# A change to a kernel

A Trainium2 kernel in raw Bass. Each change is traced through the code before it is run; then its result is given, and at the end why.

## The inputs

From the reference program:

~~~python
D_MODEL = 1024
BATCH = 1
SEQ = 256
DEPTH = 2
N_MEM = 256
EPS = 1e-6
DA_HEADS = 8
DA_HEAD_DIM = 64
DA_V_DIM = 2 * DA_HEAD_DIM
DA_WIDTH = DA_HEADS * DA_V_DIM
DA_QK_COLS = DA_HEADS * 2 * DA_HEAD_DIM
DA_LAMBDA_STD = 0.1
Q_BLOCK = 128
SSM_EXPAND = 2
SSM_INNER = SSM_EXPAND * D_MODEL
SSM_HEAD_DIM = 64
SSM_HEADS = SSM_INNER // SSM_HEAD_DIM
SSM_GROUPS = 4
SSM_STATE = 128
SSM_CONV = 5
SSM_CHUNK = 128
SSM_BC_COLS = SSM_GROUPS * SSM_STATE
SSM_CONV_CH = SSM_INNER + 2 * SSM_BC_COLS
SSM_DT_COLS = 2 * SSM_HEADS
DT_MIN = 0.001
DT_MAX = 0.1
XA_HEADS = 4
XA_HEAD_DIM = D_MODEL // XA_HEADS
XA_WIDTH = XA_HEADS * XA_HEAD_DIM
N_BRANCH = 3
GATE_COLS = N_BRANCH * D_MODEL
IN_SIZES = (DA_QK_COLS, DA_QK_COLS, DA_WIDTH, SSM_INNER, SSM_CONV_CH, SSM_DT_COLS, XA_WIDTH, GATE_COLS)
IN_COLS = sum(IN_SIZES)
BRANCH_IN = DA_WIDTH + SSM_INNER + XA_WIDTH
FFN_HIDDEN = -(-8 * D_MODEL // (3 * 256)) * 256
kernel_name = "hybrid_diffattn_bimamba2_memxattn_encoder"
~~~

The reference program's inputs, by name, type and shape:

~~~text
x: float32 [1, 256, 1024]
mem: float32 [1, 256, 1024]
mix_norm_g: float32 [2, 1024]
w_in: float32 [2, 1024, 12352]
da_lambda_q1: float32 [2, 64]
da_lambda_k1: float32 [2, 64]
da_lambda_q2: float32 [2, 64]
da_lambda_k2: float32 [2, 64]
da_subln_g: float32 [2, 128]
ssm_conv_w: float32 [2, 5, 3072]
ssm_conv_b: float32 [2, 3072]
ssm_dt_bias: float32 [2, 2, 32]
ssm_A_log: float32 [2, 2, 32]
ssm_D: float32 [2, 32]
ssm_norm_g: float32 [2, 2048]
mem_norm_g: float32 [2, 1024]
w_mem_kv: float32 [2, 1024, 2048]
w_branch: float32 [2, 4096, 1024]
w_out: float32 [2, 1024, 1024]
ffn_norm_g: float32 [2, 1024]
w_ffn_in: float32 [2, 1024, 5632]
w_ffn_out: float32 [2, 2816, 1024]
final_norm_g: float32 [1024]
~~~

## The kernel

This version passes the check below. Parts that the changes do not touch are left out, as marked.

~~~python
import math
from contextlib import ExitStack
import concourse.bass as bass
from concourse import mybir
# ... lines 5 to 10 stand in the diff
P = 128
D = 1024
T = 256
NT = T // P
KT = D // P
DEPTH = 2
EPS = 1e-6
HEADS, HALF = 8, 4
DH = 64
XH = 4
SH, SG = 32, 4
HPG = SH // SG
# ... lines 23 to 34 left out
LOOKAHEAD = 3
UT = 2
UC = 512
# ... lines 38 to 60 left out
UNITS = sum(x[2] for x in GROUPS)
# ... lines 62 to 68 left out
def layer_plan():
    after = {}
    def put(u, *step):
        after.setdefault(u, []).append(step)
# ... lines 73 to 75 left out
    for b in range(4):
        put(8 + b, "norm_turn", b)
    u = FIRST_UNIT[GI["q", 0]]
    for h in range(XH):
        put(u + 1 + 3 * h, "xa_scores", h)
# ... lines 81 to 86 stand in the diff
        put(at, "da_scores", h)
        put(at + 2, "da_combine", h)
        put(at + 3 + (h >= HALF), "da_turn", h)
        put(at + 4 + (h >= HALF), "da_values", h)
    put(u + 15, "da_norm", 0)
# ... lines 92 to 99 left out
        put(u + 4 * b + 5, "conv", 2 * b + 1)
        put(u + 4 * b + 6, "conv_silu", b)
        if b < INNER // P // 4:
            put(u + 4 * b + 9, "xs_turn", 2 * b)
            put(u + 4 * b + 10, "xs_turn", 2 * b + 1)
# ... lines 105 to 112 stand in the diff
            put(at, "off", q // 4 - 1)
# ... lines 114 to 127 stand in the diff
                put(at + 1, "ssm_norm", q // 32)
        if q in (23, 24, 27, 28):
            put(at, "ssm_out", (23, 24, 27, 28).index(q))
    for r in range(4):
        put(at + 3 + r, "ssm_out", 4 + r)
# ... lines 133 to 142 left out
        put(u + 8 + 2 * b, "mem_turn", b)
        put(u + 9 + 2 * b, "mem_split", b)
    return after
AFTER = layer_plan()
def pool_splits(u):
# ... lines 148 to 154 stand in the diff
          side_uses):
    ctx = ExitStack()
    with ctx:
        def sb(name, cols, dtype=F32):
            return ctx.enter_context(nc.sbuf_tensor(name, [P, cols], dtype))
        def sem(name):
            return ctx.enter_context(nc.semaphore(name))
        xN_t = sb("xN", NT * D)
        hH_t, hL_t = sb("hH", KT * T, F32R), sb("hL", KT * T, F32R)
        actH_t, actL_t = sb("actH", 32 * T, F32R), sb("actL", 32 * T, F32R)
        raw_t = sb("w_raw", RING * UT * UC)
        wH_t, wL_t = sb("wH", RING * UT * UC, F32R), sb("wL", RING * UT * UC, F32R)
        regA, regB, scr = sb("regA", 6144), sb("regB", 6144), sb("scr", 6400)
        dts = sb("dts", 5 * P)
        aH_t, aL_t = sb("aH", P, F32R), sb("aL", P, F32R)
        par, lp = sb("par", 3 * P), sb("lp", 192)
# ... lines 171 to 177 stand in the diff
            return ap.rearrange("p (a b) -> p a b", a=n)
        xN = v3(xN_t[:, :], NT)
        hH, hL = v3(hH_t[:, :], KT), v3(hL_t[:, :], KT)
        actH, actL = v3(actH_t[:, :], 32), v3(actL_t[:, :], 32)
# ... lines 182 to 186 left out
        BT, CT, xsN = v3(regA[:, 0:1024], SG), v3(regA[:, 1024:2048], SG), v3(regA[:, 2048:6144], NT)
        memN, mtmp = v3(regA[:, 0:2048], NT), regA[:, 2048:4096]
        prm, hN = v3(regB[:, 2048:2432], 3), v3(regB[:, 4096:6144], NT)
        qT = [v3(regB[:, 3072 * i:3072 * i + 1024], HALF) for i in range(2)]
        kT = [v3(regB[:, 3072 * i + 1024:3072 * i + 2048], HALF) for i in range(2)]
        vN = [v3(regB[:, 3072 * i + 2048:3072 * i + 3072], NT) for i in range(2)]
        zN, mrg = v3(regB[:, 0:4096], NT), v3(regB[:, 4096:6144], NT)
        rdiag, rstd = v3(regB[:, 2048:2304], NT), regB[:, 2304:2560]
        squares = [regB[:, UC * i:UC * (i + 1)] for i in range(2 * NT)]
        sc = [scr[:, 1024 * i:1024 * (i + 1)] for i in range(2)]
        attT = v3(scr[:, 2048:2560], NT)
# ... lines 198 to 215 stand in the diff
        p_mix, p_ffn, p_ssm = lp[:, 152:160], lp[:, 160:168], lp[:, 168:184]
        p_sub, p_nlam = lp[:, 184:185], lp[:, 185:186]
        r_dtb, r_A, r_D = lrow[:, 0:64], lrow[:, 64:128], lrow[:, 128:160]
        eps = small[:, 0:1]
# ... lines 220 to 230 left out
        PS = [ctx.enter_context(nc.psum_tensor(f"PS{i}", [P, 1024], F32)) for i in range(2)]
        S = [ctx.enter_context(nc.psum_tensor(f"S{i}", [P, 512], F32)) for i in range(4)]
        par_in, row_in, x_in, stored = (sem(n) for n in ("par_in", "row_in", "x_in", "stored"))
        mem_in = [sem(f"mem_in{t}") for t in range(NT)]
        raw_in = [sem(f"raw_in{s}") for s in range(RING)]
        h_done = [sem(f"h_done{s}") for s in range(RING)]
        l_done = [sem(f"l_done{s}") for s in range(RING)]
        unit_used = [sem(f"unit_used{s}") for s in range(RING)]
        psum_free = [sem(f"psum_free{i}") for i in range(2)]
        side_free = [sem(f"side_free{i}") for i in range(4)]
        tri_ready, ident_ready, ones_ready = sem("tri_ready"), sem("ident_ready"), sem("ones_ready")
        par_turned, lam_sum, lam_exp = (sem(n) for n in ("par_turned", "lam_sum", "lam_exp"))
        mem_scaled, mem_turned, mem_g, mem_h, mem_ready, mem_std = (sem(n) for n in (
            "mem_scaled", "mem_turned", "mem_g", "mem_h", "mem_ready", "mem_std"))
        x_half = sem("x_half")
        sq_done, sum_done, std_done, hn_done, h_turned, hh_done, h_ready = (sem("norm_" + n) for n in (
            "sq", "sum", "std", "scaled", "turned", "h", "ready"))
        f_turned, f_high, f_ready, f_sq, f_sum, f_std, f_diag, f_row = (sem("ffn_" + n) for n in (
            "turned", "h", "ready", "sq", "sum", "std", "diag", "row"))
        sp_pace = sem("sp_pace")
        xa_sc, xa_max, xa_exp, xa_p, xa_turned, xa_copied, xa_pv, xa_h, xa_y = (sem("xa_" + n) for n in (
            "sc", "max", "exp", "p", "turned", "copied", "pv", "h", "y"))
        da_sc, da_max, da_exp, da_att, da_turned, da_copied, da_pv, da_st, da_sd, da_n, da_yt, da_h, da_y = (
            sem("da_" + n) for n in ("sc", "max", "exp", "att", "turned", "copied", "pv", "st", "sd", "n",
                                     "yt", "h", "y"))
        conv_done, silu_done, xs_turned, xs_ready = (sem(n) for n in (
# ... lines 257 to 265 stand in the diff
        mrg_sum, mrg_turned, mrg_h, mrg_ready = (sem("mrg_" + n) for n in ("sum", "turned", "h", "ready"))
        gate_scaled, gate_done, up_done, hid_h, hid_ready = (sem(n) for n in (
            "gate_scaled", "gate_done", "up_done", "hid_h", "hid_ready"))
        fin_in, fin_sq, fin_sum, fin_std, fin_done = (sem("fin_" + n) for n in ("in", "sq", "sum", "std", "done"))
# ... lines 270 to 275 left out
        def cols(view, lay, k, col, n=UC):
# ... lines 277 to 298 left out
        def wait_full(eng, lay, g, extra=0):
# ... lines 300 to 304 left out
        def each_step(unit_fn, evac_fn, step_fn, ffn_fn):
            u = 0
            while u < UNITS:
                g = UNIT_GROUP[u]
                if GROUPS[g][:2] == ("ffn", FFN_FIRST):
                    ffn_fn(g)
                    u += 8 * FFN_LOOP
                    continue
                c = u - FIRST_UNIT[g]
                unit_fn(u, g, c)
                if c == GROUPS[g][2] - 1:
                    evac_fn(g)
                for step in AFTER.get(u, []):
                    step_fn(*step)
# ... lines 319 to 327 stand in the diff
            def load_mem():
                for t in range(NT):
                    sp.dma_start(memN[:, t, :], mem[0, P * t:P * (t + 1), :]).then_inc(mem_in[t], 16)
            load_mem()
            sp.dma_start(prm[0:120, 0:DEPTH, :], conv_w.rearrange("l t (c q) -> (t c) l q", q=P)).then_inc(par_in, 16)
            sp.dma_start(prm[120:128, 0:DEPTH, :], mem_norm_g.rearrange("l (c q) -> c l q", q=P)
                         ).then_inc(par_in, 16)
            at = 0
            for v in (conv_b, mix_norm_g, ffn_norm_g, ssm_norm_g):
                src = v.rearrange("l (c q) -> (l c) q", q=P)
                sp.dma_start(prm[at:at + src.shape[0], 2, :], src).then_inc(par_in, 16)
                at += src.shape[0]
            sp.dma_start(prm[112:114, 2, :], subln_g).then_inc(par_in, 16)
            def load(lay, u, extra=0, col=None):
                slot = u % RING
                n = use(lay, u) + extra
                g = UNIT_GROUP[u % UNITS]
                c = u % UNITS - FIRST_UNIT[g]
                kind, b = GROUPS[g][:2]
                sp.wait_ge(l_done[slot], n + 1)
                sp.sem_inc(sp_pace, 1)
                if kind == "ffn":
                    b = col if col is not None else b
                    dst = raw[:, slot].rearrange("p k (s c) -> p k s c", s=2)
                    for k in range(UT):
                        sp.dma_start(dst[:, k], w_fi_v[lay, :, UT * c + k, :, bass.ds(b * T, T)]
                                     ).then_inc(raw_in[slot], 16)
                elif kind == "dt":
                    dst = raw[:, slot].rearrange("p k c -> p (k c)")[:, 0:256].rearrange("p (k c) -> p k c", k=4)
                    sp.dma_start(dst, w_in_v[lay, :, 4 * c:4 * c + 4, DT0:DT0 + 64]).then_inc(raw_in[slot], 32)
                else:
                    src = unit_source(1 - lay if u >= UNITS else lay, g, c)
                    sp.dma_start(raw[:, slot], src).then_inc(raw_in[slot], 32)
            for u in range(LOOKAHEAD):
                load(0, u)
            with sp.Fori(0, DEPTH) as lay:
                def ffn_loads(g):
                    u0 = FIRST_UNIT[g]
# ... lines 366 to 377 stand in the diff
                sp.wait_ge(fin_done, t + 1)
                sp.dma_start(out[0, P * t:P * (t + 1), :], xN[:, t, :]).then_inc(stored, 16)
            sp.wait_ge(stored, 32)
        @block.tensor
        def _(pe):
            side = [0, 0, 0, 0]
            def take(lay, bank):
                pe.wait_ge(side_free[bank], lay * side_uses[bank] + side[bank] + 1)
                side[bank] += 1
            def mm(o, l, r, first, last):
                return nc.tensor.matmul(o, l, r, start=first, stop=last, skip_group_check=True)
            def turn(dst, src):
                for k in range(2):
                    for t in range(NT):
                        at = T * k + P * t
# ... lines 393 to 434 left out
            def unit(lay, u, g, c, extra_u=0, extra_g=0):
                kind, b, units, layout = GROUPS[g]
                slot, pair = u % RING, g % 2
                dst = PS[pair]
# ... lines 439 to 477 left out
            def step(lay, kind, i):
# ... lines 479 to 538 left out
                elif kind == "da_turn":
                    take(lay, 2)
                    pe.wait_ge(da_att, HEADS * lay + i + 1)
# ... lines 542 to 545 left out
                    ins.then_inc(da_turned, 1)
                elif kind == "da_values":
                    half, j = i // HALF, i % HALF
                    take(lay, 2)
                    pe.wait_ge(da_copied, HEADS * lay + i + 1)
# ... lines 551 to 554 left out
                    ins.then_inc(da_pv, 1)
                elif kind == "da_out":
# ... lines 557 to 562 left out
                    ins.then_inc(da_yt, 1)
                elif kind == "xs_turn":
                    take(lay, 3)
                    pe.wait_ge(silu_done, 6 * lay + i // 2 + 1)
                    t = i % 2
                    for j in range(4):
                        ins = nc.tensor.transpose(S[3][:, P * j:P * (j + 1)], cacc[i // 2 % 2][:, j, P * t:P * (t + 1)],
                                                  ident[:, :])
                    ins.then_inc(xs_turned, 1)
                elif kind == "dt_sums":
                    take(lay, 0)
                    pe.wait_ge(a_ready, lay + 1)
                    c3 = S[0][:, 0:P].rearrange("p (c j) -> p c j", c=NT)
                    aHv = aH_t[:, :].rearrange("p (c j) -> p c j", c=NT)
                    aLv = aL_t[:, :].rearrange("p (c j) -> p c j", c=NT)
                    for tri, q in ((upR, slice(0, SH)), (loR, slice(SH, 2 * SH))):
                        mm(c3[:, :, q], tri[:, :], aHv[:, :, q], True, False)
# ... lines 580 to 618 stand in the diff
                    take(lay, 3)
                    pe.wait_ge(n_done, 2 * lay + i // 4 + 1)
                    for j in range(4):
                        ins = nc.tensor.transpose(S[3][:, P * j:P * (j + 1)],
                                                  zN[:, c, P * (4 * g + j):P * (4 * g + j + 1)], ident[:, :])
# ... lines 624 to 629 left out
            with pe.Fori(0, DEPTH) as lay:
                side[:] = setup_side
                each_step(lambda u, g, c: unit(lay, u, g, c), lambda g: None, lambda *s: step(lay, *s),
# ... lines 633 to 636 left out
        def _(act):
            for s in range(RING):
                act.sem_inc(unit_used[s], 1)
            for i, v in enumerate((lq1, lk1, lq2, lk2)):
                act.dma_start(scr[:, 2048 + P * i:2048 + P * (i + 1)],
                              v.rearrange("l d -> (l d)").partition_broadcast(P)).then_inc(row_in, 16)
            rows3 = v3(rows[:, :], DEPTH)
            for at, n, v in ((0, 64, dt_bias.rearrange("l a b -> l (a b)")),
                             (64, 64, A_log.rearrange("l a b -> l (a b)")), (128, SH, D_skip)):
                act.dma_start(rows3[:, :, at:at + n], v.partition_broadcast(P)).then_inc(row_in, 16)
            act.dma_start(xN, x.rearrange("b (t p) d -> p (b t) d", p=P)).then_inc(x_in, 16)
            def split_h(lay, u, extra=0):
# ... lines 649 to 652 left out
                if GROUPS[UNIT_GROUP[u % UNITS]][0] == "dt":
                    q = slice(0, 256)
                else:
                    q = slice(0, UT * UC)
                nc.scalar.copy(wH[:, slot].rearrange("p k c -> p (k c)")[:, q],
                               raw[:, slot].rearrange("p k c -> p (k c)")[:, q]).then_inc(h_done[slot], 1)
            def evac(lay, g, extra=0):
                kind, b = GROUPS[g][:2]
                pair = g % 2
# ... lines 662 to 667 stand in the diff
                        nc.scalar.copy(dst, v3(src[:, :], 4)).then_inc(psum_free[pair], 1)
                    else:
                        dst = mvN[:, :, UC * b:UC * (b + 1)] if kind == "mv" else vN[b]
                        nc.scalar.copy(dst, v3(src[:, :], NT)).then_inc(psum_free[pair], 1)
                elif kind == "xbc":
                    wait_full(act, lay, g)
                    if b == 0:
                        act.wait_ge(da_copied, HEADS * lay + 1)
                    else:
                        act.wait_ge(conv_done, 6 * lay + b)
                    nc.scalar.copy(cin[:, :, 2:2 + T], v3(src[:, :], 4)).then_inc(psum_free[pair], 1)
# ... lines 679 to 682 left out
                elif kind.startswith("gate"):
# ... lines 684 to 687 left out
                    nc.scalar.activation(sg, src[:, :], ACT.Tanh, scale=0.5).then_inc(psum_free[pair], 1)
            def layout_of(kind):
                return "N" if kind in ("mv", "v") else "T"
            def hidden(lay, g, tile, extra=0):
# ... lines 692 to 695 left out
                nc.scalar.copy(actH_t[:, tile], hid).then_inc(hid_h, 1)
# ... lines 697 to 726 left out
            def step(lay, kind, i):
# ... lines 728 to 755 left out
                elif kind == "xa_scores":
# ... lines 757 to 762 left out
                    ins.then_inc(side_free[b], 1)
                    act.drain().then_inc(xa_exp, 1)
                elif kind == "xa_turn":
                    act.wait_ge(xa_turned, XH * lay + i + 1)
                    nc.scalar.copy(attT, v3(S[2][:, :], 2)).then_inc(side_free[2], 1)
                    act.drain().then_inc(xa_copied, 1)
                elif kind == "xa_values":
                    act.wait_ge(xa_pv, XH * lay + i + 1)
                    nc.scalar.copy(actH[:, XA_A + 2 * i:XA_A + 2 * i + 2, :], v3(S[3][:, :], 2)).then_inc(xa_h, 1)
                elif kind == "da_scores":
                    b = i % 2
                    act.wait_ge(da_max, HEADS * lay + i + 1)
# ... lines 775 to 779 left out
                elif kind == "da_turn":
                    act.wait_ge(da_turned, HEADS * lay + i + 1)
                    nc.scalar.copy(attT, v3(S[2][:, :], 2)).then_inc(side_free[2], 1)
                    act.drain().then_inc(da_copied, 1)
                elif kind == "da_values":
                    j = i % HALF
                    act.wait_ge(da_pv, HEADS * lay + i + 1)
                    if j == 0 and i > 0:
                        act.wait_ge(da_yt, 4 * lay + 2)
# ... lines 789 to 791 left out
                    ins.then_inc(side_free[2], 1)
# ... lines 793 to 799 left out
                elif kind == "da_out":
                    act.wait_ge(da_yt, 4 * lay + i + 1)
# ... lines 802 to 804 left out
                elif kind == "conv_silu":
                    act.wait_ge(conv_done, 6 * lay + i + 1)
                    nc.scalar.activation(cacc[i % 2], cacc[i % 2], ACT.Silu)
                    act.drain().then_inc(silu_done, 1)
                elif kind == "xs_turn":
                    b, t = i // 2, i % 2
                    act.wait_ge(xs_turned, 8 * lay + i + 1)
                    nc.scalar.copy(xsN[:, t, UC * b:UC * (b + 1)], S[3][:, :]).then_inc(side_free[3], 1)
                    act.drain().then_inc(xs_ready, 1)
                elif kind == "dt":
                    act.wait_ge(dt_abs, lay + 1)
                    nc.scalar.activation(dt_e, dt_e, ACT.Exp, scale=-1.0).then_inc(dt_exp, 1)
                    act.wait_ge(dt_u1, lay + 1)
                    nc.scalar.activation(dt_l, dt_u, ACT.Ln).then_inc(dt_ln, 1)
                elif kind == "dt_sums":
# ... lines 820 to 831 stand in the diff
                    nc.scalar.activation(junk[:, :], zN[:, c, UC * g:UC * (g + 1)], ACT.Square,
                                         accum_out=s4[:, i % 4:i % 4 + 1])
                    act.drain().then_inc(st_done, 1)
                elif kind == "ssm_norm":
                    nc.scalar.activation(r4, s4, ACT.Sqrt, bias=eps, scale=1.0 / 512).then_inc(sd_done, 1)
                elif kind == "ssm_out":
# ... lines 838 to 840 left out
                    nc.scalar.copy(actH[:, t0:t0 + 4, P * c:P * (c + 1)], v3(gtmp, 4)).then_inc(gh_done, 1)
# ... lines 842 to 872 left out
        def _(pool):
# ... lines 874 to 890 left out
            def split_l(lay, u, extra=0):
# ... lines 892 to 895 left out
                q = slice(0, 256 if GROUPS[UNIT_GROUP[u % UNITS]][0] == "dt" else UT * UC)
                pool.wait_ge(h_done[slot], n + 1)
                nc.gpsimd.tensor_tensor(wL[:, slot].rearrange("p k c -> p (k c)")[:, q],
                                        raw[:, slot].rearrange("p k c -> p (k c)")[:, q],
                                        wH[:, slot].rearrange("p k c -> p (k c)")[:, q].bitcast(F32),
                                        ALU.subtract).then_inc(l_done[slot], 1)
# ... lines 902 to 934 stand in the diff
            with pool.Fori(0, DEPTH) as lay:
                def ffn_loop(g):
                    u0 = FIRST_UNIT[g]
                    with pool.Fori(0, FFN_LOOP) as i:
                        for c in range(8):
                            split_l(lay, u0 + c + LOOKAHEAD, 2 * i)
                def group_end(g):
                    kind, b = GROUPS[g][:2]
                    if kind == "br2":
                        pool.wait_ge(br_done, 2 * lay + b + 1)
                        q = mrg[:, :, UC * b:UC * (b + 1)]
                        nc.gpsimd.tensor_tensor(q, q, v3(sg, NT), ALU.add)
# ... lines 947 to 949 left out
        def _(dve):
            v = nc.vector
            for s in range(RING):
                dve.sem_inc(l_done[s], 1)
            for i in range(4):
                dve.sem_inc(side_free[i], 1)
            dve.sem_inc(psum_free[0], 1)
            def split_l(lay, u, extra=0):
# ... lines 958 to 963 left out
                v.tensor_tensor(wL[:, slot].rearrange("p k c -> p (k c)")[:, q],
                                raw[:, slot].rearrange("p k c -> p (k c)")[:, q],
                                wH[:, slot].rearrange("p k c -> p (k c)")[:, q].bitcast(F32),
                                ALU.subtract).then_inc(l_done[slot], 1)
# ... lines 968 to 971 left out
            def gains(g, n, width):
                return g.unsqueeze(2).broadcast_to([P, n, width])
# ... lines 974 to 991 left out
            def mem_split(n, b, g):
                at = b + 1 if n is None else 4 * n + 4 + b + 1
                part = v3(mtmp[:, 512 * b:512 * (b + 1)], 2)
                dve.wait_ge(mem_turned, at)
                v.tensor_tensor(part, v3(S[b][:, :], 2), gains(g[:, 2 * b:2 * b + 2], 2, T), ALU.mult
                                ).then_inc(side_free[b], 1)
                dve.drain().then_inc(mem_g, 1)
                dve.wait_ge(mem_h, at)
                q = slice(MEM_A + 2 * b, MEM_A + 2 * b + 2)
                low(actL[:, q, :], part, actH[:, q, :]).then_inc(mem_ready, 1)
            def evac(lay, g, extra=0):
                kind, b = GROUPS[g][:2]
                pair = g % 2
                src = PS[pair]
                cols = slice(UC * b, UC * (b + 1))
                if kind == "dt":
# ... lines 1008 to 1031 left out
                    low(aL_t[:, :], aN, aH_t[:, :]).then_inc(a_ready, 1)
# ... lines 1033 to 1056 left out
            def hidden(lay, g, tile, extra=0):
# ... lines 1058 to 1063 left out
                v.tensor_tensor(v3(hid, 2), v3(PS[pair][:, 512:1024], 2), r2, ALU.mult).then_inc(psum_free[pair], 1)
# ... lines 1065 to 1074 left out
            def low_turned(b, gain, ready):
# ... lines 1076 to 1078 left out
                ins.then_inc(side_free[b], 1)
                dve.drain().then_inc(ready, 1)
            def step(lay, kind, i):
# ... lines 1082 to 1094 left out
                elif kind == "mrg_turn":
                    for b in range(2 * i, 2 * i + 2):
                        q = slice(MRG_A + 2 * b, MRG_A + 2 * b + 2)
                        dve.wait_ge(mrg_h, 4 * lay + b + 1)
                        low(actL[:, q, :], v3(S[b][:, :], 2), actH[:, q, :], 0.5).then_inc(side_free[b], 1)
# ... lines 1100 to 1117 left out
                elif kind == "xa_scores":
# ... lines 1119 to 1122 left out
                    v.tensor_scalar(nmx[b][:, 0:2], mx[b][:, 0:2], -1.0 / 16.0, None, ALU.mult).then_inc(xa_max, 1)
# ... lines 1124 to 1130 left out
                elif kind == "xa_values":
                    dve.wait_ge(xa_h, XH * lay + i + 1)
                    q = slice(XA_A + 2 * i, XA_A + 2 * i + 2)
                    low(actL[:, q, :], v3(S[3][:, :], 2), actH[:, q, :]).then_inc(side_free[3], 1)
                    dve.drain().then_inc(xa_y, 1)
                elif kind == "da_scores":
                    b = i % 2
                    dve.wait_ge(da_sc, HEADS * lay + i + 1)
                    if i >= 2:
                        dve.wait_ge(da_turned, HEADS * lay + i - 1)
                    else:
                        dve.wait_ge(xa_turned, XH * lay + XH)
                    for m in range(2):
                        v.scalar_tensor_tensor(sc[b][:, 512 * m:512 * (m + 1)], dist[:, :], -8.0 * slope(i),
                                               S[m][:, :], ALU.mult, ALU.add).then_inc(side_free[m], 1)
# ... lines 1146 to 1148 left out
                    v.tensor_scalar(nmx[b], mx[b], -0.125, None, ALU.mult).then_inc(da_max, 1)
                elif kind == "da_combine":
                    b = i % 2
                    dve.wait_ge(da_exp, HEADS * lay + i + 1)
# ... lines 1153 to 1166 left out
                elif kind == "da_out":
                    dve.wait_ge(da_h, 4 * lay + i + 1)
                    q = slice(DA_A + 2 * i, DA_A + 2 * i + 2)
                    low(actL[:, q, :], v3(S[3][:, :], 2), actH[:, q, :], p_sub).then_inc(side_free[3], 1)
                    dve.drain().then_inc(da_y, 1)
                elif kind == "conv":
# ... lines 1173 to 1178 left out
                    for j in js:
                        t = 4 * b + j
                        v.tensor_scalar(cacc[b % 2][:, j, :], cin[:, j, 0:T], p_cw[:, t:t + 1], p_cb[:, t:t + 1],
                                        ALU.mult, ALU.add)
                    for k in range(1, CONV):
                        dve.drain()
                        for j in js:
                            q = CONV_T * k + 4 * b + j
                            v.scalar_tensor_tensor(cacc[b % 2][:, j, :], cin[:, j, k:k + T], p_cw[:, q:q + 1],
                                                   cacc[b % 2][:, j, :], ALU.mult, ALU.add)
                    done = dve.drain()
# ... lines 1190 to 1195 stand in the diff
                    v.tensor_tensor(wgt, S[0][:, P:2 * P], cs, ALU.subtract).then_inc(side_free[0], 1)
# ... lines 1197 to 1229 stand in the diff
                    d = 1 - c
                    dve.wait_ge(off_done, 8 * lay + i + 1)
                    q = 64 * c + SH * d + HPG * g
                    v.tensor_tensor(v3(ytmp, HPG), v3(S[3][:, :], HPG), gains(eo[:, q:q + HPG], HPG, DH), ALU.mult)
                    dve.drain().then_inc(side_free[3], 1)
                    dve.wait_ge(diag_done, 16 * lay + 2 * i + 2)
                    v.tensor_tensor(ytmp, ytmp, S[2][:, :], ALU.add)
                    dve.drain().then_inc(side_free[2], 1)
                    dve.wait_ge(xsd_done, 8 * lay + i + 1)
                    v.tensor_tensor(ytmp, ytmp, xsd, ALU.add)
# ... lines 1240 to 1254 left out
                elif kind == "ssm_out":
                    g, c = i // 2, i % 2
                    dve.wait_ge(yt_done, 8 * lay + i + 1)
                    v.tensor_tensor(v3(gtmp, 4), v3(S[3][:, :], 4), gains(p_ssm[:, 4 * g:4 * g + 4], 4, P),
                                    ALU.mult).then_inc(side_free[3], 1)
# ... lines 1260 to 1262 left out
                    low(actL[:, t0:t0 + 4, P * c:P * (c + 1)], v3(gtmp, 4),
                        actH[:, t0:t0 + 4, P * c:P * (c + 1)])
                    dve.drain().then_inc(ssm_y, 1)
            dve.wait_ge(tri_ready, 1)
# ... lines 1267 to 1274 stand in the diff
            dve.wait_ge(row_in, 16 * ROW_LOADS)
            lam = scr[:, 2048:2560].rearrange("p (a q c) -> p a q c", a=2, q=2)
            v.tensor_tensor(v3(scr[:, 4096:4352], 2), lam[:, :, 0, :], lam[:, :, 1, :], ALU.mult)
            dve.drain()
            v.tensor_reduce(lam4, scr[:, 4096:4352].rearrange("p (a c) -> p a c", a=4), AX.X, ALU.add)
# ... lines 1280 to 1289 left out
            dve.sem_inc(x_half, 2)
# ... lines 1291 to 1298 left out
            with dve.Fori(0, DEPTH) as lay:
# ... lines 1300 to 1305 left out
                def group_end(g):
                    kind, b = GROUPS[g][:2]
                    if kind == "ffn":
                        if b == 0:
                            dve.wait_ge(f_row, lay + 1)
                            v.tensor_copy(rstd, S[0][:, 0:T]).then_inc(side_free[0], 1)
# ... lines 1312 to 1350 left out
~~~

## The check

Each version is built for the chip and then run in the instruction-level simulator with its race detector on. The run must end, and the outputs must be finite and agree with the reference within bounds. A version can fail by a data race, a semaphore race, a deadlock, NaN or inf, wrong values, a read of memory that it has not written, or a refusal by the build. The simulator fills memory that was never written with NaN and refuses most reads of bytes that still belong to an earlier tile.

## Change 1, to the kernel above

~~~diff
--- before.py
+++ after.py
@@ -5,6 +5,7 @@
 F32 = mybir.dt.float32
 F32R = mybir.dt.float32r
 BF16 = mybir.dt.bfloat16
+U32 = mybir.dt.uint32
 ACT = mybir.ActivationFunctionType
 ALU = mybir.AluOpType
 AX = mybir.AxisListType
@@ -81,6 +82,8 @@
         put(u + 3 + 3 * h, "xa_turn", h)
         put(u + 4 + 3 * h, "xa_values", h)
     put(u + 6, "dt_sums", 0)
+    put(u + 7, "cs_turn", 0)
+    put(u + 9, "cs_base", 0)
     u = FIRST_UNIT[GI["q", 1]]
     for h in range(HEADS):
         at = u + (1 + 3 * h if h < HALF else 4 * h)
@@ -105,8 +108,14 @@
     u = FIRST_UNIT[GI["z", 0]]
     ticks = SG * NT * 4
     start, per = u + 5, 1.28
+    put(u + 3, "cb_diag", 0)
+    put(u + 4, "d_gain", 0)
     for q in range(0, ticks, 2):
-        put(start + int(per * q) - 3, "spread", q // 2)
+        put(start + int(per * q) - 4, "rows", q // 2)
+        put(start + int(per * q) - 2, "diff", q // 2)
+        put(start + int(per * q) - 1, "decay_exp", q // 2)
+    for g in range(SG):
+        put(start + int(per * 8 * g) - 2, "cb", g)
     for q in range(ticks + 3):
         at = start + int(per * q)
         if q % 4 == 1 and q > 1:
@@ -114,14 +123,10 @@
         if q < ticks:
             if q % 4 == 2:
                 put(at, "scale", q // 4)
-            if q % 2 == 0:
-                put(at, "decay_sums", q // 2)
-            if q % 8 == 1:
-                put(at, "cb", q // 8)
             if q % 2 == 1:
                 put(at, "decay", q // 2)
-        if q >= 4 and q % 2 == 0:
-            put(at, "diag", q // 2 - 2)
+        if q >= 3 and q % 2 == 1:
+            put(at, "diag", q // 2 - 1)
         if q >= 6 and q % 4 == 2:
             put(at, "assemble", q // 4 - 1)
             if q in (18, 34):
@@ -148,7 +153,7 @@
     u %= UNITS
     mixing = FIRST_UNIT[GI["q", 0]] <= u < FIRST_UNIT[GI["gate1", 1]]
     return u % 2 == 1 and not mixing
-SIDE_USES = [28, 22, 32, 36]
+SIDE_USES = [18, 17, 33, 36]
 PAR_LOADS, ROW_LOADS = 7, 7
 def build(nc, x, mem, mix_norm_g, w_in, lq1, lk1, lq2, lk2, subln_g, conv_w, conv_b, dt_bias, A_log, D_skip,
           ssm_norm_g, mem_norm_g, w_mem_kv, w_branch, w_out, ffn_norm_g, w_ffn_in, w_ffn_out, final_norm_g, out,
@@ -171,7 +176,9 @@
         rows, lrow = sb("rows", 2 * 160), sb("lrow", 160)
         dist = sb("dist", NT * T, BF16)
         ident = sb("ident", P)
-        upR, loR, onesR, afterR, beforeR = (sb(n, P, F32R) for n in ("upR", "loR", "onesR", "afterR", "beforeR"))
+        upR, loR, onesR = (sb(n, P, F32R) for n in ("upR", "loR", "onesR"))
+        cboff_t = sb("cboff", T)
+        cs_rows = nc.dram_tensor("cs_rows", (NT, 2 * SH, P), F32, kind="Internal").ap()
         small = sb("small", 96)
         junk = sb("junk", UC, BF16)
         def v3(ap, n):
@@ -198,18 +205,18 @@
         yN = v3(scr[:, 2560:3584], HALF * NT)
         cin = v3(scr[:, 3584:4624], 4)
         cacc = [BT, CT]
-        M = [scr[:, 512 * i:512 * (i + 1)] for i in range(4)]
-        cbm = scr[:, 2048:2560].rearrange("p (d c l) -> p d c l", d=2, c=NT)
-        cboff = v3(scr[:, 6144:6400], NT)
+        RF = [v3(scr[:, at:at + 512], 4) for at in (0, 512)]
+        RB = [v3(scr[:, at:at + 512], 4) for at in (1024, 1536, 2048, 4096, 4608)]
+        cboff = [v3(t, NT) for t in (scr[:, 6144:6400], cboff_t[:, :])]
+        cbprod = v3(scr[:, 2560:3584], SG)
+        csT = regB[:, 3072:3200]
         ytmp, xsd, xw = (scr[:, 2560 + 512 * i:3072 + 512 * i] for i in range(3))
         gtmp = ytmp
-        xdt = [[scr[:, 4096 + 512 * d + 256 * hf:4352 + 512 * d + 256 * hf] for d in range(2)] for hf in range(2)]
-        spH, spL = ([t[:, 16 + 2 * i:18 + 2 * i, :].rearrange("p a b -> p (a b)") for i in range(4)]
-                    for t in (actH, actL))
         sg = scr[:, 5120:6144]
         hid = scr[:, 0:512]
         gB = scr[:, 1024:2048]
         dtv, aN, cs, eo, wgt = (dts[:, P * i:P * (i + 1)] for i in range(5))
+        lnd, dgain = aN, aN[:, 0:NT * SH]
         dt_e, dt_u, dt_x, dt_l, dt_c = (scr[:, P * i:P * (i + 1)] for i in range(5))
         ones = onesR[:, :].bitcast(F32)
         p_cw, p_cb = lp[:, 0:120], lp[:, 128:152]
@@ -257,9 +264,13 @@
             "conv_done", "silu_done", "xs_turned", "xs_ready"))
         dt_abs, dt_exp, dt_u1, dt_ln, a_ready, cs_done, cs_sub, cs_exp, dt_ready = (sem(n) for n in (
             "dt_abs", "dt_exp", "dt_u1", "dt_ln", "a_ready", "cs_done", "cs_sub", "cs_exp", "dt_ready"))
-        cb_done, cb_ready, spread_done, bc_done, exp_done, m_done, diag_done = (sem("ssm_" + n) for n in (
-            "cb", "cb_ready", "spread", "decay", "exp", "m", "diag"))
-        xdt_done = sem("ssm_xdt")
+        cb_done, cb_ready, diff_done, exp_done, m_done, diag_done = (sem("ssm_" + n) for n in (
+            "cb", "cb_ready", "diff", "exp", "m", "diag"))
+        rowf_in = [sem(f"rowf_in{b}") for b in range(len(RF))]
+        rowb_in = [sem(f"rowb_in{b}") for b in range(len(RB))]
+        cst_turned, cst_copied, cst_stored, log_done = (sem(n) for n in (
+            "cst_turned", "cst_copied", "cst_stored", "dt_log"))
+        prod_done, cbdiag_done, dgain_done = sem("cb_prod"), sem("cb_diag"), sem("d_gain")
         xw_done, off_done, xsd_done, y_done, st_done, sd_done, n_done, yt_done, g_done, gh_done, ssm_y = (
             sem("ssm_" + n) for n in ("xw", "off", "xsd", "y", "st", "sd", "n", "yt", "g", "gh", "out"))
         sg_used, br_done = sem("sg_used"), sem("br_done")
@@ -319,9 +330,10 @@
                 u += 1
         def hidden_tiles(i, c):
             return bass.ds((4 * i + 2 * (FFN_FIRST + c // 4)) * T, 2 * T)
-        def pair_heads(i, d):
-            job, hf = i // 2, i % 2
-            return 64 * (job % 2) + SH * d + HPG * (job // 2) + 4 * hf
+        def tick(i):
+            return i // 4, i // 2 % 2, i % 2
+        def landed(lay, i, bufs):
+            return 16 * (len(range(i % len(bufs), 4 * SG, len(bufs))) * lay + i // len(bufs) + 1)
         block = ctx.enter_context(nc.Block())
         @block.sync
         def _(sp):
@@ -366,12 +378,30 @@
                     with sp.Fori(0, FFN_LOOP) as i:
                         for c in range(8):
                             load(lay, u0 + c + LOOKAHEAD, 2 * i, FFN_FIRST + 2 * i + (c + LOOKAHEAD) // 4)
-                def step(kind, i):
+                def step(lay, kind, i):
                     if kind == "mem_load":
                         sp.wait_ge(y_done, 8 * lay + 8)
                         sp.sem_inc(sp_pace, 1)
                         load_mem()
-                each_step(lambda u, g, c: load(lay, u + LOOKAHEAD), lambda g: None, step, ffn_loads)
+                    elif kind == "rows":
+                        g, c, hf = tick(i)
+                        if i == 0:
+                            sp.wait_ge(cst_stored, 16 * lay + 16)
+                            sp.wait_ge(da_pv, HEADS * lay + HEADS)
+                        else:
+                            sp.wait_ge(diff_done, 16 * lay + i - 1)
+                        if i == 3:
+                            sp.wait_ge(conv_done, 6 * lay + 6)
+                        elif i >= len(RB):
+                            sp.wait_ge(diag_done, 16 * lay + i - len(RB) + 1)
+                        sp.sem_inc(sp_pace, 1)
+                        q = slice(HPG * g + 4 * hf, HPG * g + 4 * hf + 4)
+                        sp.dma_start(RF[i % len(RF)], cs_rows[c, q, :].partition_broadcast(P)
+                                     ).then_inc(rowf_in[i % len(RF)], 16)
+                        q = slice(SH + HPG * g + 4 * hf, SH + HPG * g + 4 * hf + 4)
+                        sp.dma_start(RB[i % len(RB)], cs_rows[c, q, :].partition_broadcast(P)
+                                     ).then_inc(rowb_in[i % len(RB)], 16)
+                each_step(lambda u, g, c: load(lay, u + LOOKAHEAD), lambda g: None, lambda *s: step(lay, *s), ffn_loads)
             sp.wait_ge(hid_ready, N_FFN * DEPTH)
             sp.dma_start(gB, final_norm_g.partition_broadcast(P)).then_inc(fin_in, 16)
             for t in range(NT):
@@ -580,39 +610,42 @@
                         mm(c3[:, :, q], tri[:, :], aLv[:, :, q], False, True)
                     mm(S[0][:, P:2 * P], onesR[:, :], aH_t[:, :], True, False)
                     mm(S[0][:, P:2 * P], onesR[:, :], aL_t[:, :], False, True).then_inc(cs_done, 1)
+                elif kind == "cs_turn":
+                    take(lay, 1)
+                    pe.wait_ge(cs_sub, lay + 1)
+                    nc.tensor.transpose(S[1][:, 0:P], cs, ident[:, :]).then_inc(cst_turned, 1)
+                elif kind == "cb_diag":
+                    take(lay, 2)
+                    pe.wait_ge(prod_done, lay + 1)
+                    for c in range(NT):
+                        for g in range(SG):
+                            ins = mm(S[2][:, SG * c + g:SG * c + g + 1], cbprod[:, g, P * c:P * (c + 1)], ones[:, 0:1],
+                                     True, True)
+                    ins.then_inc(cbdiag_done, 1)
                 elif kind == "cb":
-                    take(lay, 0)
+                    take(lay, i % 2)
                     if i == 0:
                         pe.wait_ge(silu_done, 6 * lay + 6)
                     for c in range(NT):
-                        ins = mm(S[0][:, T * c:T * (c + 1)], BT[:, i, P * c:P * (c + 1)], CT[:, i, :], True, True)
+                        ins = mm(S[i % 2][:, T * c:T * (c + 1)], BT[:, i, P * c:P * (c + 1)], CT[:, i, :], True, True)
                     ins.then_inc(cb_done, 1)
                 elif kind == "off":
                     take(lay, 3)
                     c = i % 2
                     pe.wait_ge(xw_done, 8 * lay + i + 1)
                     pe.wait_ge(cb_ready, SG * lay + i // 2 + 1)
-                    mm(S[3][:, :], cboff[:, 1 - c, :], xw, True, True).then_inc(off_done, 1)
-                elif kind == "decay_sums":
-                    take(lay, i % 2)
-                    pe.wait_ge(spread_done, 16 * lay + i + 1)
-                    for d, strict in enumerate((afterR, beforeR)):
-                        at = 2 * (i % 2) + d
-                        mm(S[i % 2][:, :], strict[:, :], spH[at], d == 0, False)
-                        ins = mm(S[i % 2][:, :], strict[:, :], spL[at], False, d == 1)
-                    ins.then_inc(bc_done, 1)
+                    mm(S[3][:, :], cboff[i // 2 % 2][:, 1 - c, :], xw, True, True).then_inc(off_done, 1)
                 elif kind == "diag":
-                    job, hf = i // 2, i % 2
-                    g, c = job // 2, job % 2
+                    g, c, hf = tick(i)
                     if hf == 0:
                         take(lay, 2)
-                    pe.wait_ge(xdt_done, 16 * lay + i + 1)
+                    if i == 0:
+                        pe.wait_ge(xs_ready, 8 * lay + 8)
                     pe.wait_ge(m_done, 16 * lay + i + 1)
                     for j in range(4):
                         h = 4 * hf + j
-                        for d in range(2):
-                            ins = mm(S[2][:, DH * h:DH * (h + 1)], M[2 * (i % 2) + d][:, P * j:P * (j + 1)],
-                                     xdt[hf][d][:, DH * j:DH * (j + 1)], h == 0 and d == 0, d == 1)
+                        ins = mm(S[2][:, DH * h:DH * (h + 1)], RB[i % len(RB)][:, j, :],
+                                 xsN[:, c, UC * g + DH * h:UC * g + DH * (h + 1)], h == 0, True)
                     ins.then_inc(diag_done, 1)
                 elif kind == "ssm_out":
                     g, c = i // 2, i % 2
@@ -662,6 +695,8 @@
                 src = PS[pair]
                 if kind in ("mk", "xq", "q", "k", "mv", "v"):
                     wait_full(act, lay, g)
+                    if kind == "q" and b == 1:
+                        act.wait_ge(cst_stored, 16 * lay + 16)
                     if layout_of(kind) == "T":
                         dst = {"mk": mkT, "xq": xqT}[kind][:, 4 * b:4 * b + 4, :] if kind in ("mk", "xq") else (
                             qT if kind == "q" else kT)[b]
@@ -820,12 +855,21 @@
                     act.wait_ge(cs_sub, lay + 1)
                     nc.scalar.activation(eo, cs, ACT.Exp)
                     nc.scalar.activation(wgt, wgt, ACT.Exp).then_inc(cs_exp, 1)
-                elif kind == "decay":
-                    act.wait_ge(bc_done, 16 * lay + i + 1)
+                    nc.scalar.activation(lnd, lnd, ACT.Ln).then_inc(log_done, 1)
+                elif kind == "cs_turn":
+                    act.wait_ge(cst_turned, lay + 1)
+                    nc.scalar.copy(csT, S[1][:, 0:P]).then_inc(side_free[1], 1)
+                    act.drain().then_inc(cst_copied, 1)
+                    act.wait_ge(cst_copied, lay + 1)
+                    act.dma_start(cs_rows.rearrange("c j l -> (c j) l"), csT).then_inc(cst_stored, 16)
+                elif kind == "cb":
+                    act.wait_ge(cb_done, SG * lay + i + 1)
                     if i >= 2:
-                        act.wait_ge(diag_done, 16 * lay + i - 1)
-                    nc.scalar.activation(M[2 * (i % 2) + 1], S[i % 2][:, :], ACT.Exp).then_inc(side_free[i % 2], 1)
-                    act.drain().then_inc(exp_done, 1)
+                        act.wait_ge(off_done, 8 * lay + 2 * i - 2)
+                    nc.scalar.copy(cboff[i % 2], v3(S[i % 2][:, P:P + T], 2)).then_inc(cb_ready, 1)
+                elif kind == "decay_exp":
+                    act.wait_ge(diff_done, 16 * lay + i + 1)
+                    nc.scalar.activation(RB[i % len(RB)], RB[i % len(RB)], ACT.Exp).then_inc(exp_done, 1)
                 elif kind == "assemble":
                     g, c = i // 2, i % 2
                     act.wait_ge(y_done, 8 * lay + i + 1)
@@ -902,33 +946,25 @@
             def step(lay, kind, i):
                 if kind == "scale":
                     g, c = i // 2, i % 2
-                    if i > 0:
+                    if i == 0:
+                        pool.wait_ge(xs_ready, 8 * lay + 8)
+                        pool.wait_ge(dt_ready, lay + 1)
+                        pool.wait_ge(conv_done, 6 * lay + 6)
+                    else:
                         pool.wait_ge(off_done, 8 * lay + i)
                     q = 64 * (1 - c) + SH * (1 - c) + HPG * g
                     nc.gpsimd.tensor_tensor(v3(xw, HPG), v3(xsN[:, 1 - c, UC * g:UC * (g + 1)], HPG),
                                             wgt[:, q:q + HPG].unsqueeze(2).broadcast_to([P, HPG, DH]),
                                             ALU.mult).then_inc(xw_done, 1)
-                elif kind == "decay":
-                    g, c, hf = i // 4, i // 2 % 2, i % 2
-                    if i == 0:
-                        pool.wait_ge(xs_ready, 8 * lay + 8)
-                        pool.wait_ge(dt_ready, lay + 1)
-                        pool.wait_ge(conv_done, 6 * lay + 6)
-                        pool.wait_ge(da_yt, 4 * lay + 4)
-                    if i >= 2:
-                        pool.wait_ge(diag_done, 16 * lay + i - 1)
-                    at = UC * g + 256 * hf
-                    for d in range(2):
-                        q = pair_heads(i, d)
-                        ins = nc.gpsimd.tensor_tensor(v3(xdt[hf][d], 4), v3(xsN[:, c, at:at + 256], 4),
-                                                      dtv[:, q:q + 4].unsqueeze(2).broadcast_to([P, 4, DH]), ALU.mult)
-                    ins.then_inc(xdt_done, 1)
                 elif kind == "off":
                     g, c = i // 2, i % 2
-                    if i > 0:
+                    if i == 0:
+                        pool.wait_ge(dgain_done, lay + 1)
+                    else:
                         pool.wait_ge(y_done, 8 * lay + i)
                     nc.gpsimd.tensor_tensor(v3(xsd, HPG), v3(xsN[:, c, UC * g:UC * (g + 1)], HPG),
-                                            r_D[:, HPG * g:HPG * (g + 1)].unsqueeze(2).broadcast_to([P, HPG, DH]),
+                                            dgain[:, SH * c + HPG * g:SH * c + HPG * (g + 1)].unsqueeze(2)
+                                            .broadcast_to([P, HPG, DH]),
                                             ALU.mult).then_inc(xsd_done, 1)
             for u in range(LOOKAHEAD):
                 split_l(0, u)
@@ -1190,6 +1226,7 @@
                     if i % 2 == 1:
                         done.then_inc(conv_done, 1)
                 elif kind == "dt_sums":
+                    v.tensor_scalar(lnd, dtv, 1e-37, None, ALU.max)
                     dve.wait_ge(cs_done, lay + 1)
                     v.tensor_copy(cs, S[0][:, 0:P])
                     dve.drain()
@@ -1197,33 +1234,46 @@
                     dve.drain().then_inc(cs_sub, 1)
                     dve.wait_ge(cs_exp, lay + 1)
                     v.tensor_tensor(wgt, wgt, dtv, ALU.mult).then_inc(dt_ready, 1)
-                elif kind == "spread":
-                    if i >= 2:
-                        dve.wait_ge(bc_done, 16 * lay + i - 1)
-                    for d, tri in enumerate((upR, loR)):
-                        q = pair_heads(i, d)
-                        for dst, a in ((spH, aH_t), (spL, aL_t)):
-                            v.tensor_tensor(v3(dst[2 * (i % 2) + d], 4),
-                                            tri[:, :].bitcast(F32).unsqueeze(1).broadcast_to([P, 4, P]),
-                                            gains(a[:, q:q + 4].bitcast(F32), 4, P), ALU.mult)
-                    dve.drain().then_inc(spread_done, 1)
-                elif kind == "cb":
-                    dve.wait_ge(cb_done, SG * lay + i + 1)
-                    if i > 0:
-                        dve.wait_ge(off_done, 8 * lay + 2 * i)
+                elif kind == "cs_base":
+                    dve.wait_ge(log_done, lay + 1)
+                    dve.wait_ge(cst_turned, lay + 1)
+                    v.tensor_tensor(cs, cs, lnd, ALU.subtract)
+                    dve.drain()
+                elif kind == "cb_diag":
+                    dve.wait_ge(silu_done, 6 * lay + 6)
+                    dve.wait_ge(da_yt, 4 * lay + 4)
+                    v.tensor_tensor(cbprod, BT, CT, ALU.mult).then_inc(prod_done, 1)
+                elif kind == "d_gain":
+                    dve.wait_ge(cbdiag_done, lay + 1)
                     for c in range(NT):
-                        for d, tri in enumerate((upR, loR)):
-                            v.tensor_tensor(cbm[:, d, c, :], S[0][:, (T + P) * c:(T + P) * c + P],
-                                            tri[:, :].bitcast(F32), ALU.mult)
-                    v.tensor_copy(cboff, v3(S[0][:, P:P + T], 2)).then_inc(side_free[0], 1)
-                    dve.drain().then_inc(cb_ready, 1)
+                        q = 2 * SH * c + SH
+                        ins = v.tensor_tensor(v3(dgain[:, SH * c:SH * (c + 1)], SG), v3(dtv[:, q:q + SH], SG),
+                                              gains(S[2][:, SG * c:SG * (c + 1)], SG, HPG), ALU.mult)
+                    ins.then_inc(side_free[2], 1)
+                    dve.drain()
+                    v.tensor_tensor(v3(dgain, NT), v3(dgain, NT), r_D.unsqueeze(1).broadcast_to([P, NT, SH]),
+                                    ALU.add).then_inc(dgain_done, 1)
+                elif kind == "diff":
+                    g, c, hf = tick(i)
+                    at = HPG * g + 4 * hf
+                    f, b = RF[i % len(RF)], RB[i % len(RB)]
+                    for d, (side, row, bufs) in enumerate(((f, rowf_in, RF), (b, rowb_in, RB))):
+                        q = 2 * SH * c + SH * d + at
+                        dve.wait_ge(row[i % len(bufs)], landed(lay, i, bufs))
+                        v.tensor_tensor(side, side, gains(cs[:, q:q + 4], 4, P), ALU.subtract)
+                    dve.drain()
+                    v.copy_predicated(b, upR[:, :].bitcast(U32).unsqueeze(1).broadcast_to([P, 4, P]), f)
+                    dve.drain().then_inc(diff_done, 1)
                 elif kind == "decay":
-                    c = i // 2 % 2
+                    g, c, hf = tick(i)
+                    if i % 4 == 0:
+                        dve.wait_ge(cb_done, SG * lay + g + 1)
                     dve.wait_ge(exp_done, 16 * lay + i + 1)
-                    e = v3(M[2 * (i % 2) + 1], 4)
-                    for d in range(2):
-                        v.tensor_tensor(v3(M[2 * (i % 2) + d], 4), e,
-                                        cbm[:, d, c, :].unsqueeze(1).broadcast_to([P, 4, P]), ALU.mult)
+                    e = RB[i % len(RB)]
+                    ins = v.tensor_tensor(e, e, S[g % 2][:, (T + P) * c:(T + P) * c + P].unsqueeze(1).broadcast_to([P, 4, P]),
+                                          ALU.mult)
+                    if i % 4 == 3:
+                        ins.then_inc(side_free[g % 2], 1)
                     dve.drain().then_inc(m_done, 1)
                 elif kind == "assemble":
                     g, c = i // 2, i % 2
@@ -1267,8 +1317,6 @@
             for i, t in enumerate((upR, loR, onesR)):
                 v.tensor_copy(t[:, :], scr[:, 2560 + P * i:2560 + P * (i + 1)])
             dve.drain().then_inc(ones_ready, 1)
-            for i, t in enumerate((afterR, beforeR)):
-                v.tensor_tensor(t[:, :], scr[:, 2816:2944], scr[:, 2560 + P * i:2560 + P * (i + 1)], ALU.subtract)
             v.tensor_scalar(scr[:, 3584:4096], scr[:, 3072:3584], -1.0, None, ALU.mult)
             dve.drain()
             v.tensor_tensor(dist[:, :], scr[:, 3072:3584], scr[:, 3584:4096], ALU.max)
~~~

### Trace

1. The diff, hunk by hunk.
- `U32` is added.
- Plan: `cs_turn` at u+7 and `cs_base` at u+9 from q0. From z, `cb_diag` is at z+3 and `d_gain` at z+4, with `rows`, `diff`, `decay_exp` and `cb` per tick. `spread` and `decay_sums` go, and `diag` moves to odd q.
- `SIDE_USES` becomes [18, 17, 33, 36].
- Tensors: `afterR` and `beforeR` go; `cboff_t` and DRAM `cs_rows` arrive.
- `scr` views: `RF`, `RB`, `cboff`, `cbprod`. Also `csT` in `regB`, and `lnd`/`dgain` over `aN`.
- Semaphores: row, `cst_*`, log, prod and dgain ones.
- `tick` and `landed` replace `pair_heads`.
- SP gains row loads. PE gains `cs_turn` and `cb_diag` and changes `cb`, `off`, `diag`.
- ACT: a `q` wait, `Ln`, `cs_turn`, the `cb` copy, `decay_exp`.
- Pool: `scale` and `off` waits; `decay` removed.
- DVE: `lnd`, `cs_base`, `cb_diag`, `d_gain`, `diff`, `decay`; setup loses two masks.

2. Bank counts. Bank 0 loses 4 `cb` and 8 `decay_sums` and gains `cb` 0 and 2: 28-12+2=18. Bank 1 loses 8 and gains `cs_turn` and `cb` 1 and 3: 22-8+3=17. Bank 2 gains `cb_diag`: 33. Each new take has one free: ACT's copy to `csT`, DVE's `d_gain`, and `decay` at `i % 4 == 3`. The counts agree.

3. Space. `cboff_t` takes 256 fp32 columns, and the two removed masks gave back 2×128. Net growth is zero.

4. Is the new formula the old one? Old PE sums gave cs_f[l]-cs_f[m] for l≥m and cs_b[l]-cs_b[m] for l≤m, multiplied by CB and dt. New `side - cs` uses `cs - lnd`, so the exponent is the difference plus ln dt[m]. `copy_predicated(b, upR..., f)` takes the forward side where m≤l, diagonal included. The diagonal therefore lacks dt_b·CB[l,l]. `d_gain` adds it: `dtv` at `q = 2 * SH * c + SH` (the backward columns) times the `cb_diag` sum, plus `r_D`. `xsd` then multiplies `xsN` by `dgain`. The backward values for l>m, which could be large and positive, are replaced before `Exp`. The algebra closes, and `max` with 1e-37 keeps `Ln` finite.

5. cs chain. DVE writes `lnd`, then copies `cs` and drains, and later drains with `cs_sub`. PE transposes `cs` after `cs_sub`; ACT reads `cs` and `lnd` after it too. Does `cs_base` overwrite `cs` too early? It waits `log_done` (ACT FIFO, after the `eo` read) and `cst_turned` (PE read). Closed. At u+7 the list has `xa_scores` 2 before `cs_turn`, and DVE meets `dt_sums` at u+6, so PE finds `cs_sub` coming.

6. `csT` is regB 3072:3200, inside `qT[1]`. ACT writes `csT` after `cst_turned`, drains, waits `cst_copied`, and starts the DMA. The next writer is ACT's `q` evacuation with b==1, which waits `cst_stored, 16 * lay + 16`. Earlier use by `zN` of the previous layer is read out before ACT's `ssm_out` copies. The views of lines 182 to 186 are left out; nothing printed places another live view there.

7. Rows, SP. Tick 0 waits `cst_stored` and `da_pv` 8, so `sc` and `attT` (scr 0:2560) are free. Tick 1 uses RF[1] and RB[1], in the same area. Tick 2 reuses RF[0] and waits `diff_done` 1. Tick 3 writes RB[3] at 4096, over `cin`, and waits `conv_done` 6; RB[4] follows it. Tick 5 reuses RB[0] and waits `diag_done` 1. Tick 15 waits `diff_done` 14 and `diag_done` 11, which is diag 10, the previous user of RB[0]. Correct.

8. `landed`: RB[0] has ticks 0, 5, 10, 15, so 4 per layer; the others have 3; RF has 8. Layer 1 tick 0 on RB waits 16·(4+0+1)=80, which is four layer-0 loads plus one. Only one load is in flight per semaphore, so the shared-semaphore hazard the Trainium skill's DMA page describes does not arise.

9. PSUM collision: do ACT's `cb` copy and DVE's `decay` read bank S[g%2] together? The PSUM page makes even two reads collide. For g=0, `cb` is at z+3 and `decay_exp` 0 at z+4; for g=2, `int(20.48)-2=18` and 19. ACT issues the copy before the exp, and DVE waits `exp_done` 16·lay+i+1 first. ScalarE's queue is described as strict FIFO, and completion of the exp follows the copy. `decay` 4g+3 then frees the bank, later than both. Closed.

10. `cboff[i % 2]` reuse: `cb` 2 waits `off_done` 2, meaning offs 0 and 1, its old readers; `cb` 3 waits 4. off 1 is at q=9 (int 11.52=11), `cb` 2 at 18: no cycle.

11. `diag`: tick i at q=2i+3, `decay` i at q=2i+1, `assemble` k at q=4k+6, diag 2k+1 at q=4k+5. The last diag is 15 at q=33, inside `range(35)`. A bank-2 take at q=4k+3 follows assemble k-1 at 4k+2. Only h==0 has start; that clears the bank's bits, so later heads find clear bits in their own columns and overwrite. Operands are both F32.

12. `cbprod` over `yN`, `ytmp`, `xsd`: DVE writes after `da_yt` 4 and `silu_done` 6; PE reads it; DVE's `d_gain` waits `cbdiag_done` before any `ytmp`, and Pool's first `xsd` waits `dgain_done`. Could the `da_yt` wait at z+3 block DVE for ever? The plan lines for the second `da_norm` and `da_out` are left out. If the q1, k1, v1 and xbc groups fill 36 units, z is q1+36 and head 7's `da_values` at q1+33 comes first; no printed line puts `da_out` later than z+3.

13. Removed waits. Pool `decay` carried `xs_ready`, `dt_ready`, `conv_done` and `da_yt`. `scale` 0 now has the first three, DVE `cb_diag` the fourth, and PE `diag` 0 takes `xs_ready`. Of the named `scr` views, `xw` (3584:4096) overlaps `cin` only. Closed.

14. Operand legality. `cb_diag` has F32 lhsT [128,128] and F32 moving [128,1]. `decay` has one PSUM input. The mask is a 4-byte bitcast of 1.0/0.0. `dgain` overwrites `lnd` only after `cs_base` on the same engine, and in layer 1 `aN` is rewritten after DVE waited `xsd_done` 8. All hold.

15. Weighing: the riskiest new access is the ACT and DVE sharing of S[0]/S[1], closed by `dve.wait_ge(exp_done, 16 * lay + i + 1)`; next comes row-buffer reuse, closed by `diag_done`. The remaining doubt is the unseen placement of `da_out`. A pass is forecast.

Verdict before the run: it passes the check (chance of passing: 82 in 100).

### Result

The version passed the check.

## Why change 1 passed

A near version deadlocked:

~~~text
DeadlockException: Deadlock detected!
simulate(): machine quiescent with 33 timeline(s) still parked — deadlock:
  core 0 I-4238: parked on SemWait { wait: SyncWait { sync_type: semaphore, id: 114, ant_name: Some("l_done0"), wait_mode: sem_ge_reg, wait_value: None, wait_reg: Some("PE_tmp_4235") }, receive_overhead_ns: 29 }
  core 0 I-712: parked on SemWait { wait: SyncWait { sync_type: semaphore, id: 197, ant_name: Some("ssm_diag"), wait_mode: sem_ge_reg, wait_value: None, wait_reg: Some("SP_tmp_709") }, receive_overhead_ns: 0 }
[cut]
~~~

From that version to this one (the hunks that bear on the fault; 10 others are left out):

~~~diff
--- before.py
+++ after.py
@@ -112,6 +112,7 @@
     put(u + 4, "d_gain", 0)
     for q in range(0, ticks, 2):
-        put(start + int(per * q) - 6, "rows", q // 2)
-        put(start + int(per * q) - 3, "diff", q // 2)
+        put(start + int(per * q) - 4, "rows", q // 2)
+        put(start + int(per * q) - 2, "diff", q // 2)
+        put(start + int(per * q) - 1, "decay_exp", q // 2)
     for g in range(SG):
         put(start + int(per * 8 * g) - 2, "cb", g)
@@ -123,10 +124,8 @@
             if q % 4 == 2:
                 put(at, "scale", q // 4)
-            if q % 2 == 0:
-                put(at, "decay_exp", q // 2)
             if q % 2 == 1:
                 put(at, "decay", q // 2)
-        if q >= 4 and q % 2 == 0:
-            put(at, "diag", q // 2 - 2)
+        if q >= 3 and q % 2 == 1:
+            put(at, "diag", q // 2 - 1)
         if q >= 6 and q % 4 == 2:
             put(at, "assemble", q // 4 - 1)
@@ -206,8 +206,9 @@
         cin = v3(scr[:, 3584:4624], 4)
         cacc = [BT, CT]
-        R = [scr[:, at:at + 1024] for at in (0, 1024, 4096)]
-        cboff = [v3(scr[:, at:at + 256], NT) for at in (6144, 2048)]
+        RF = [v3(scr[:, at:at + 512], 4) for at in (0, 512)]
+        RB = [v3(scr[:, at:at + 512], 4) for at in (1024, 1536, 2048, 4096, 4608)]
+        cboff = [v3(t, NT) for t in (scr[:, 6144:6400], cboff_t[:, :])]
         cbprod = v3(scr[:, 2560:3584], SG)
-        csT = regB[0:2 * SH, 3072:3328]
+        csT = regB[:, 3072:3200]
         ytmp, xsd, xw = (scr[:, 2560 + 512 * i:3072 + 512 * i] for i in range(3))
         gtmp = ytmp
@@ -386,13 +388,18 @@
                         if i == 0:
                             sp.wait_ge(cst_stored, 16 * lay + 16)
-                            sp.wait_ge(da_turned, HEADS * lay + HEADS)
-                        elif i == 2:
+                            sp.wait_ge(da_pv, HEADS * lay + HEADS)
+                        else:
+                            sp.wait_ge(diff_done, 16 * lay + i - 1)
+                        if i == 3:
                             sp.wait_ge(conv_done, 6 * lay + 6)
-                        elif i >= 3:
-                            sp.wait_ge(diag_done, 16 * lay + i - 2)
+                        elif i >= len(RB):
+                            sp.wait_ge(diag_done, 16 * lay + i - len(RB) + 1)
                         sp.sem_inc(sp_pace, 1)
-                        src = cs_rows[c].rearrange("(d h) l -> d h l", d=2)[:, HPG * g + 4 * hf:HPG * g + 4 * hf + 4]
-                        sp.dma_start(R[i % 3].rearrange("p (d h l) -> p d h l", d=2, h=4), src.partition_broadcast(P)
-                                     ).then_inc(rows_in[i % 3], 16)
+                        q = slice(HPG * g + 4 * hf, HPG * g + 4 * hf + 4)
+                        sp.dma_start(RF[i % len(RF)], cs_rows[c, q, :].partition_broadcast(P)
+                                     ).then_inc(rowf_in[i % len(RF)], 16)
+                        q = slice(SH + HPG * g + 4 * hf, SH + HPG * g + 4 * hf + 4)
+                        sp.dma_start(RB[i % len(RB)], cs_rows[c, q, :].partition_broadcast(P)
+                                     ).then_inc(rowb_in[i % len(RB)], 16)
                 each_step(lambda u, g, c: load(lay, u + LOOKAHEAD), lambda g: None, lambda *s: step(lay, *s), ffn_loads)
             sp.wait_ge(hid_ready, N_FFN * DEPTH)
~~~

The easiest place to break is the shared SP queue: it carries row loads and weight loads in program order, the weight loads three units ahead (`LOOKAHEAD`). A row load that waits on `diag_done` also holds back every later weight load, and PE takes a unit's weights before that unit's steps.

In the near version `R` had three buffers, so `rows` 3 waited for `diag` 0. With `int(per * q) - 6`, `rows` 3 (q=6) stood at start+1; `diag` 0 (q=4) stood at start+5. Before blocking, SP had issued weights through start+4. The weights of start+5 came after the wait, and PE needed them before `diag` 0. The message fits: SP parked on `ssm_diag`, PE on `l_done0`; the exact layer and tick are only likely.

This version has five `RB` buffers. The first such wait is `rows` 5, at start+int(12.8)-4 = start+8, while `diag` 0 is at start+3, so its weights were issued long before. The line that keeps it right is `elif i >= len(RB): sp.wait_ge(diag_done, 16 * lay + i - len(RB) + 1)` with the new placements. Reuse of `RF` needs only `diff_done`: `rows` 2 at start+1 needs `diff` 0 at start-2.

The deciding rule, in-order issue on one queue, comes from the code and the message.

On a chip. No chip run of this version is shown, and a pass in the simulator leaves that open.

The trace in hindsight. The forecast was right. Step 7 came nearest: it fixed the counts, such as `diag_done` 11 for tick 15, but asked only whether a buffer was free. It never set the SP unit of a row wait against the PE unit of the `diag` it awaits, so the lookahead cycle stayed unexamined; step 10 did that comparison for `cboff` only. No step that the forecast rests on is false; step 1 lists `cb` as per tick, but the plan puts it once per group (`for g in range(SG)`). Step 12 guessed that z is q1+36 and rested on the left-out placement of `da_out`; step 6 rested on left-out views. The pass settles both doubts for this run.

To carry over. When a load with a buffer-reuse wait joins an in-order queue that also prefetches weights, compare the unit of the wait plus the lookahead with the unit of the step that releases the buffer.
